# A change to a kernel

A Trainium2 kernel in Tile. Each change is traced through the code before it is run; then its result is given, and at the end why.

## The inputs

From the reference program:

~~~python
D_MODEL = 1024
BATCH = 1
SEQ = 256
DEPTH = 2
CTX_LEN = 256
GRID_W = 64
HEAD_DIM = 64
ROPE_BASE = 10000.0
EPS = 1e-6
BLOCK = 128
DIFF_HEADS = D_MODEL // (2 * HEAD_DIM)
DIFF_V_DIM = 2 * HEAD_DIM
HY_WIDTH = D_MODEL
HY_BANDS = 16
HY_EMB_DIM = 1 + 2 * HY_BANDS
HY_FF = 64
HY_FAST_DECAY = 0.3
HY_SLOW_DECAY = 1.5
HY_TARGET = 1e-2
SHORT_CONV = 3
SWA_Q_HEADS = D_MODEL // HEAD_DIM
SWA_KV_HEADS = 4
SWA_GROUP = SWA_Q_HEADS // SWA_KV_HEADS
WINDOW = 128
N_BRANCH = 3
N_EXPERTS = 16
D_EXPERT = 1024
CAPACITY_FACTOR = 2
IN_WIDTHS = (DIFF_HEADS * 2 * HEAD_DIM, DIFF_HEADS * 2 * HEAD_DIM, DIFF_HEADS * DIFF_V_DIM,
             3 * HY_WIDTH, SWA_Q_HEADS * HEAD_DIM, SWA_KV_HEADS * HEAD_DIM, SWA_KV_HEADS * HEAD_DIM,
             N_BRANCH * D_MODEL)
D_IN = sum(IN_WIDTHS)
kernel_name = "hybrid_diffattn_hyena_swa_ecmoe_dit"
_drawn_inputs = setup_inputs
def setup_inputs(seed: int = 0) -> dict:
    key = jax.random.key(seed)
    ks = jax.random.split(key, 28)
    D, L = D_MODEL, DEPTH
    def nrm(k, shape, s):
        return jax.random.normal(k, shape, jnp.float32) * s
    return {
        'x': nrm(ks[0], (BATCH, SEQ, D), 1.0),
        'c': nrm(ks[1], (BATCH, D), 1.0),
        'ctx': nrm(ks[2], (BATCH, CTX_LEN, D), 1.0),
        'c_ctx': nrm(ks[3], (D,), 1.0),
        'w_mod': nrm(ks[4], (L, D, 6 * D), 0.5 * D ** -0.5),
        'b_mod': nrm(ks[5], (L, 6 * D), 0.02),
        'norm1_g': 1.0 + nrm(ks[6], (L, D), 0.02),
        'norm2_g': 1.0 + nrm(ks[7], (L, D), 0.02),
        'w_in': nrm(ks[8], (L, D, D_IN), D ** -0.5),
        'diff_lambda': nrm(ks[9], (L, 4, HEAD_DIM), 0.1),
        'diff_subln_g': 1.0 + nrm(ks[10], (L, DIFF_V_DIM), 0.02),
        'hy_conv_w': nrm(ks[11], (L, SHORT_CONV, 3 * HY_WIDTH), SHORT_CONV ** -0.5),
        'hy_conv_b': nrm(ks[12], (L, 3 * HY_WIDTH), 0.02),
        'hy_ff_w1': nrm(ks[13], (L, HY_EMB_DIM, HY_FF), HY_EMB_DIM ** -0.5),
        'hy_ff_b1': nrm(ks[14], (L, HY_FF), 0.02),
        'hy_ff_w2': nrm(ks[15], (L, HY_FF, HY_FF), HY_FF ** -0.5),
        'hy_ff_b2': nrm(ks[16], (L, HY_FF), 0.02),
        'hy_ff_w3': nrm(ks[17], (L, HY_FF, 2 * HY_WIDTH), HY_FF ** -0.5),
        'hy_sin_freq': 1.0 + nrm(ks[18], (L, HY_FF), 0.02),
        'hy_bias': nrm(ks[19], (L, HY_WIDTH), 1.0),
        'swa_sink': nrm(ks[20], (L, SWA_Q_HEADS), 0.5),
        'w_branch': nrm(ks[21], (L, N_BRANCH, D, D), D ** -0.5),
        'w_out': nrm(ks[22], (L, D, D), D ** -0.5),
        'router_w': nrm(ks[23], (L, D, N_EXPERTS), D ** -0.5),
        'moe_w1': nrm(ks[24], (L, N_EXPERTS, D, D_EXPERT), D ** -0.5),
        'moe_w3': nrm(ks[25], (L, N_EXPERTS, D, D_EXPERT), D ** -0.5),
        'moe_w2': nrm(ks[26], (L, N_EXPERTS, D_EXPERT, D), D_EXPERT ** -0.5),
        'final_g': 1.0 + nrm(ks[27], (D,), 0.02),
    }
def setup_inputs(seed=0):
    import zlib
    import numpy as np
    out = dict(_drawn_inputs(seed))
    spreads = {}
    factors = {'norm1_g': 4.652,
     'norm2_g': 6.616,
     'diff_lambda': 6.986,
     'diff_subln_g': 64.0,
     'hy_conv_b': 4.914,
     'hy_ff_b1': 8.0,
     'hy_ff_b2': 8.0,
     'hy_sin_freq': 8.0,
     'swa_sink': 8.0,
     'final_g': 9.661}
    for name, (base, spread) in spreads.items():
        noise = np.random.default_rng([zlib.crc32(name.encode()), seed]).standard_normal(out[name].shape)
        drawn = base * np.exp(spread * noise) if base else spread * noise
        out[name] = __import__('jax').numpy.asarray(drawn.astype(out[name].dtype))
    for name, factor in factors.items():
        out[name] = (out[name] * factor).astype(out[name].dtype)
    return out
~~~

## The kernel

This version passes the check below. Parts that the changes do not touch are left out, as marked.

~~~python
import math
from collections import deque
from contextlib import ExitStack
import numpy as np
import concourse.bass as bass
import concourse.tile as tile
from concourse import mybir
from concourse._compat import with_exitstack
F32 = mybir.dt.float32
F32R = mybir.dt.float32r
BF = mybir.dt.bfloat16
I32 = mybir.dt.int32
AF = mybir.ActivationFunctionType
OP = mybir.AluOpType
AX = mybir.AxisListType
D = 1024
KT = 8
T = 256
L = 2
NE = 16
# ... lines 21 to 32 left out
def constants():
    f = np.float32
    ident = np.eye(128, dtype=f)
    tok = np.arange(T)
    row = (tok // GRID_W).astype(f)
# ... lines 38 to 54 left out
    fc, fs = np.cos(t[:, None] * w[None, :]), np.sin(t[:, None] * w[None, :])
# ... lines 56 to 61 left out
    emb = np.concatenate([tl.astype(np.float64), np.cos(a), -np.sin(a)], axis=-1).T.astype(f)
    dl = np.abs(np.linspace(math.log(1e-2) / 0.3, math.log(1e-2) / 1.5, D, dtype=f))
    dec = np.exp((-tl * dl).astype(np.float64)).astype(f)
# ... lines 65 to 72 left out
    def alloc(self, task=None):
# ... lines 74 to 81 left out
        self.arena, self.task, self.slab, self.i = arena, task, slab, i
# ... lines 83 to 101 left out
class Background:
    def __init__(self, width=4, rate=0.8):
        self.wait, self.live = deque(), deque()
        self.width, self.rate = width, rate
        self.credit = 0.0
        self.now = 0.0
        self.arena = Arena()
    def add(self, group, gen, need=0):
        self.wait.append(Task(group, gen, need))
# ... lines 111 to 118 left out
    def step(self, t):
        t0 = self.now
# ... lines 121 to 131 left out
    def pump(self, ns):
        self.credit = min(self.credit + ns * self.rate, 3000.0)
        self.start()
        if self.credit > 0:
            for t in self.live:
                if t.ready <= self.now:
                    self.step(t)
                    break
# ... lines 140 to 143 left out
    def drain(self, group):
        while any(t.group == group for t in (*self.live, *self.wait)):
            self.force()
# ... lines 147 to 149 left out
class Kernel:
    def __init__(self, ctx, tc, A, out, dbg=None, layers=L, stop=None):
        self.tc, self.nc, self.A, self.out, self.dbg = tc, tc.nc, A, out, dbg or {}
        self.layers, self.stop = layers, stop
        self.cnt = 0
        self.one = ctx.enter_context(tc.tile_pool(name="one", bufs=1))
# ... lines 156 to 159 left out
        self.bg = Background()
        self.Y, self.K = {}, {}
        self.flip = 0
    def sb(self, tag, shape, dt=F32, name="w"):
        self.cnt += 1
        return self.pool.tile(shape, dt, name=f"{name}_{self.cnt}", tag=tag, bufs=BUFS[tag])
    def keep(self, shape, dt=F32, name="k"):
        self.cnt += 1
        return self.one.tile(shape, dt, name=f"{name}_{self.cnt}")
    def bank(self, shape, tag="b"):
        self.cnt += 1
        return self.ps.tile(shape, F32, name=f"p_{self.cnt}", tag=tag, bufs={"b": 5, "d": 2, "m": 1}[tag])
    def tiny(self, n, dt=F32):
        return self.sb("t", [128, n], dt, "t")
    def mm(self, out, lhsT, rhs, start, stop, tiles=1):
        n = int(np.prod(out.shape[1:]))
        self.bg.now += max(56.0, n * (1.67 if lhsT.dtype == F32 else 0.42)) / tiles
        self.nc.tensor.matmul(out, lhsT=lhsT, rhs=rhs, start=start, stop=stop, skip_group_check=tiles > 1)
    def mm3(self, out, a, b, start, stop):
# ... lines 179 to 181 left out
        self.mm(out, al, bh, False, stop)
    def tr(self, out, in_):
        n = in_.shape[0]
        self.bg.now += 119.0
        self.nc.tensor.transpose(out, in_, self.ident[:n, :n])
    def acopy(self, out, in_, scale=1.0):
        self.nc.scalar.activation(out, in_, AF.Copy, scale=scale)
    def vcopy(self, out, in_):
        self.nc.vector.tensor_copy(out, in_)
    def copy(self, out, in_):
        self.flip ^= 1
        (self.acopy if self.flip else self.vcopy)(out, in_)
    def tt(self, out, a, b, op, eng=None):
        (eng or self.nc.vector).tensor_tensor(out=out, in0=a, in1=b, op=op)
    def stt(self, out, in0, scalar, in1, op0, op1):
        self.nc.vector.scalar_tensor_tensor(out=out, in0=in0, scalar=scalar, in1=in1, op0=op0, op1=op1)
# ... lines 198 to 203 left out
    def split(self, hi, lo, src, eng=None):
        self.acopy(hi, src)
        self.tt(lo, src, hi.bitcast(F32), OP.subtract, eng)
# ... lines 207 to 209 left out
    def rsqrt(self, out, ssum, n, inv):
# ... lines 211 to 220 left out
        for i in range(4):
# ... lines 222 to 225 left out
            self.stt(o, a, 1.5, y, OP.add, OP.mult)
            y = o
    def setup(self):
        nc, A = self.nc, self.A
        self.cst = self.keep([128, 672], name="cst")
        nc.scalar.dma_start(self.cst, A["cst"])
        self.ident = self.cst[:, 0:128]
# ... lines 233 to 235 left out
        cc = self.sb("a2", [16, 128], name="cc")
        nc.scalar.dma_start(cc[0:8], A["c"].rearrange("b (k p) -> (b k) p", p=128))
        nc.scalar.dma_start(cc[8:16], A["c_ctx"].rearrange("(k p) -> k p", p=128))
        xt = self.sb("a16", [128, 4, D], name="xtok")
        for i in range(2):
            nc.sync.dma_start(xt[:, i, :], A["x"][0, i * 128:(i + 1) * 128, :])
        for i in range(2):
            nc.sync.dma_start(xt[:, 2 + i, :], A["ctx"][0, i * 128:(i + 1) * 128, :])
        self.modc = [self.keep([128, 6, KT, 2], name=f"mod{l}") for l in range(L)]
        self.mod_raw = {}
        for i in range(4):
            t = self.sb("a16", [128, 2, 2 * D], name="wm0")
            nc.sync.dma_start(t, A["w_mod"][0].rearrange("(k p) n -> p k n", p=128)[:, 2 * i:2 * i + 2, 0:2 * D])
            for k in range(2):
                for v in range(2):
                    self.mod_raw[0, v, 2 * i + k] = t[:, k, v * D:(v + 1) * D]
        rows = []
        for l in range(L):
            ra = self.sb("a2", [128, 128], name="ra")
            rb = self.sb("a2", [128, 128], name="rb")
            r = 0
            for src in (A["b_mod"][l], A["norm1_g"][l], A["norm2_g"][l], A["hy_bias"][l], A["hy_conv_b"][l],
                        A["diff_subln_g"][l], A["final_g"]):
# ... lines 259 to 262 left out
            nc.scalar.dma_start(rb[0:72], A["hy_conv_w"][l].rearrange("j (k p) -> (j k) p", p=128))
            rows.append((ra, rb, r))
        lamr = self.sb("a2", [128, 512], name="lamr")
        nc.scalar.dma_start(lamr, A["diff_lambda"].rearrange("l a d -> (l a d)").partition_broadcast(128))
        self.sink = self.keep([128, 32], name="sink")
        self.nsink = self.keep([128, 32], name="nsink")
        nc.scalar.dma_start(self.sink, A["swa_sink"].rearrange("l h -> (l h)").partition_broadcast(128))
        hyr = self.sb("a1", [6, 64], name="hyr")
        for l in range(L):
            for j, n in enumerate(("hy_sin_freq", "hy_ff_b1", "hy_ff_b2")):
                nc.scalar.dma_start(hyr[l * 3 + j:l * 3 + j + 1], A[n][l:l + 1])
        self.wr = self.keep([128, L, KT, NE], name="wr")
        for l in range(L):
            nc.scalar.dma_start(self.wr[:, l], A["router_w"][l].rearrange("(k p) e -> p k e", p=128))
        st2 = self.sb("a4", [128, 640], name="st2")
        nc.scalar.dma_start(st2, A["cst2"])
        self.ones = self.keep([128, 128], name="ones")
        nc.vector.memset(self.ones, 1.0)
# ... lines 281 to 283 left out
        self.tr(p, cc)
        cT, th = self.tiny(16), self.tiny(16)
        self.vcopy(cT, p)
        nc.scalar.activation(th, cT, AF.Tanh, scale=0.5)
        self.stt(cT, th, 1.0, cT, OP.add, OP.mult)
# ... lines 289 to 292 left out
        xT = self.sb("a16", [128, KT, 512], name="xT")
        pss = self.bank([128, 4], "m")
        for k in range(KT):
            p = self.bank([128, 512])
            for i in range(4):
                self.tr(p[:, i * 128:(i + 1) * 128], xt[:, i, k * 128:(k + 1) * 128])
            self.copy(xT[:, k, :], p)
            self.sq_add(pss, xT[:, k, :], k, 4)
        self.xT = xT
        rinv = self.tiny(4)
        self.rsqrt(rinv, pss, 4, 1.0 / D)
        rb = self.bcast_rows(rinv, 4)
        self.spill = self.dram.tile([128, KT, 512], F32, name="spill")
        nc.gpsimd.dma_start(self.spill, xT)
        self.ts(self.nsink, self.sink, -1.0, None, OP.mult)
        self.tri = self.keep([128, 128], BF, name="tri")
        self.vcopy(self.tri, st2[:, 0:128])
        self.mask = self.keep([128, 2, 256], BF, name="mask")
        self.vcopy(self.mask.rearrange("p a b -> p (a b)"), st2[:, 128:640])
        self.identb = self.keep([128, 128], BF, name="identb")
        self.vcopy(self.identb, self.ident)
        self.prm = []
        for l in range(L):
            ra, rb_, r = rows[l]
            p = self.bank([128, 256])
            self.tr(p[:, 0:r], ra[0:r])
            self.tr(p[:, 128:200], rb_[0:72])
            q = self.keep([128, 200], name="prm")
            self.vcopy(q[:, 0:r], p[:, 0:r])
            self.vcopy(q[:, 128:200], p[:, 128:200])
# ... lines 323 to 326 left out
        self.tr(p[0:64, 0:6], hyr)
        self.hyc = self.keep([64, 6], name="hyc")
        self.vcopy(self.hyc, p[0:64, 0:6])
        lv = lamr.rearrange("p (l a d) -> p l a d", l=L, a=4)
        pr = self.sb("a2", [128, L, 2, 64], name="pr")
        self.tt(pr, lv[:, :, 0:4:2, :], lv[:, :, 1:4:2, :], OP.mult)
        sm = self.tiny(4)
        nc.vector.reduce_sum(sm.rearrange("p (l a) -> p l a", l=L), pr, axis=AX.X)
        ex = self.tiny(4)
        nc.scalar.activation(ex, sm, AF.Exp)
        self.nlam = self.keep([128, L], name="nlam")
        self.gsub = self.keep([128, L], name="gsub")
        for l in range(L):
            li = 0.8 - 0.6 * math.exp(-0.3 * l)
            self.stt(self.nlam[:, l:l + 1], ex[:, 2 * l + 1:2 * l + 2], -li, ex[:, 2 * l:2 * l + 1], OP.add, OP.subtract)
            self.ts(self.gsub[:, l:l + 1], self.prm[l]["subg"], 1.0 - li, None, OP.mult)
# ... lines 343 to 349 stand in the diff
    def sq_add(self, pss, x, k, nt):
        sq = self.sb("a2", [128, nt * 128], name="sq")
        self.nc.scalar.activation(sq, x, AF.Square)
        for i in range(nt):
            self.mm(pss[:, i:i + 1], sq[:, i * 128:(i + 1) * 128], self.ones[:, 0:1], k == 0 and i == 0, k == KT - 1 and i == nt - 1)
    def bcast_rows(self, r, nt):
        p = self.bank([128, nt * 128])
        for i in range(nt):
            dg = self.sb("a1", [128, 128], name="dg")
            self.ts(dg, self.ident, r[:, i:i + 1], None, OP.mult)
            self.mm(p[:, i * 128:(i + 1) * 128], self.ones, dg, True, True)
        rb = self.sb("a2", [128, nt * 128], name="rb")
        self.vcopy(rb, p)
        return rb
    def mod_load(self, l, v, k):
# ... lines 365 to 381 stand in the diff
            yield 2000.0
        p = self.bank([128, 2, 4, 32])
        for i in range(2):
            self.tr(p[:, i].rearrange("p c j -> p (c j)"), m[:, i * 128:(i + 1) * 128])
        o = self.modc[l][:, v].rearrange("p (c i) s -> p c i s", i=2)
        b = self.prm[l]["bmod"][:, v * 8:(v + 1) * 8].rearrange("p (c i) -> p c i", i=2)
        for i in range(2):
            self.tt(o[:, :, i, :], p[:, i, :, 0:2], b[:, :, i, None].to_broadcast([128, 4, 2]), OP.add)
        yield 0.0
    def mod_G(self, l, v):
        g = self.prm[l]["n1" if v == 1 else "n2"]
# ... lines 393 to 400 stand in the diff
                self.router_prep(0)
            if (l, v) == (1, 4):
                self.router_prep(1)
    def router_prep(self, l):
        if l == 0:
            self.gw, self.cr = {}, {}
        ns = 2 if l < L - 1 else 1
        gw = self.keep([128, ns, KT, NE], name="gw")
        cr = self.keep([128, ns, NE], name="cr")
        p = self.bank([128, ns, NE])
        for s in range(ns):
            self.tt(gw[:, s], self.wr[:, l], self.modc[l][:, 4, :, s:s + 1].to_broadcast([128, KT, NE]), OP.mult)
            for k in range(KT):
                sh = self.sb("a1", [128, 128], name="shb")
                self.ts(sh, self.ones, self.modc[l][:, 3, k, s:s + 1], None, OP.mult)
                self.mm(p[:, s], sh, self.wr[:, l, k, :], k == 0, k == KT - 1)
        self.vcopy(cr, p)
        self.gw[l], self.cr[l] = gw, cr
    def dft_consts(self):
        t = self.sb("a16", [128, 2, 4, 2, 256], F32R, name="dfth")
        for j in range(2):
            raw = self.sb("a4", [128, 2, 2, 256], name="dftr")
# ... lines 423 to 432 stand in the diff
        c1 = 6.28125
        c2 = float((np.array(2 * math.pi - c1, np.float32).view(np.uint32) & np.uint32(0xFFFFF000)).view(np.float32))
        c3 = 2 * math.pi - c1 - c2
# ... lines 436 to 470 stand in the diff
                    p = self.bank([128, W])
                    self.mm(p, z[:, tt * 128:(tt + 1) * 128], w3[:, d, :], True, True)
                    self.tt(h[d][:, tt, :], p, dec[:, tt, :], OP.mult)
# ... lines 474 to 485 stand in the diff
                hs = part(4 + j)
                if j == 0:
                    nc.vector.memset(h[1][0:1, 0, :], 0.0)
                self.tt(hs, h[0], h[1], op)
                hh = self.sb("a2", [128, 2, W], F32R, name="hh")
                hl = self.sb("a2", [128, 2, W], F32R, name="hl")
                self.split(hh, hl, hs)
                yield 3000.0
                dh, dl = self.dft[j]
                for ft in range(2):
                    p = self.bank([128, W])
                    for tt in range(2):
                        sl = slice(ft * 128, (ft + 1) * 128)
                        self.mm3(p, (dh[:, tt, sl], dl[:, tt, sl]), (hh[:, tt], hl[:, tt]), tt == 0, tt == 1)
                    self.tt(K[:, j, ft, c0:c0 + W], p, rn, OP.mult)
                    yield 0.0
        self.K[l] = K
    def make_h(self, rb, l, nt=512):
        hi = self.sb("a16", [128, KT, nt], F32R, name="hhi")
        lo = self.sb("a16", [128, KT, nt], F32R, name="hlo")
        m = self.modc[l]
        for k in range(KT):
            x = self.sb("a2", [128, nt], name="hx")
            self.tt(x, self.xT[:, k, :], rb, OP.mult)
            for s in range(2):
                v = x[:, s * 256:(s + 1) * 256]
                self.nc.scalar.activation(v, v, AF.Identity, bias=m[:, 0, k, s:s + 1], scale=m[:, 1, k, s:s + 1])
            self.split(hi[:, k, :], lo[:, k, :], x, self.nc.gpsimd if k % 2 else None)
# ... lines 514 to 518 left out
    def split_block(self, b):
        b.wh = self.sb("a4", [128, KT, 128], F32R, name="wh")
        b.wl = self.sb("a4", [128, KT, 128], F32R, name="wl")
        self.split(b.wh, b.wl, b.raw, self.nc.gpsimd)
# ... lines 523 to 527 left out
    def run_blocks(self, bl, nl, ahead=2):
        ns = 0
        for j, b in enumerate(bl):
# ... lines 531 to 540 left out
            for k in range(KT):
                t0 = self.bg.now
                self.mm3(p, (b.wh[:, k], b.wl[:, k]), (hi[:, k, 0:b.n], lo[:, k, 0:b.n]), k == 0, k == KT - 1)
                if k < KT - 1:
                    self.bg.pump(self.bg.now - t0)
            b.evac(p)
            self.bg.pump(self.bg.now - t0)
    def rope(self, raw, n=256):
        v = raw[:, 0:n]
        sh = self.sb("a1", [128, n], name="sh")
# ... lines 551 to 554 left out
    def turn(self, w, task):
        n = w.n
        p = self.bank([128, n, 128])
        for i in range(n):
            self.tr(p[:, i], w.ap[:, i * 128:(i + 1) * 128])
        w.drop()
        o = self.bg.arena.alloc(task)
# ... lines 562 to 564 left out
    def diff_task(self, l, h, q, k, vr, nq):
        return lambda task: self.diff_gen(task, l, h, q, k, vr, nq)
    def diff_gen(self, task, l, h, q, k, vr, nq):
        nc = self.nc
        ar = self.bg.arena
        p = self.bank([128, 4, 128])
        for i in range(4):
            self.tr(p[:, i], vr.ap[:, i * 128:(i + 1) * 128])
        vr.drop()
        vs = ar.alloc(task)
        vt = vs.v(4, 128)
        self.vcopy(vt, p)
        yield 2500.0
        y = self.sb("a2", [128, nq, 128], name="yd")
        ss = self.tiny(4)
        def scores(t):
            k0, n = (0, 512) if t < 2 else (256, 256)
            P, sm, nm = [], self.tiny(2), self.tiny(2)
            for m in range(2):
                p = self.bank([128, n])
                r = slice(m * 64, m * 64 + 64)
                self.mm(p, q.ap[r, t * 128:(t + 1) * 128], k.ap[r, k0:k0 + n], True, True)
                nc.vector.reduce_max(nm[:, m:m + 1], p, axis=AX.X, negate=True)
                e = ar.alloc(task)
# ... lines 589 to 596 left out
            self.stt(a, b, c, a, OP.mult, OP.add)
# ... lines 598 to 600 left out
        def pv(t, w):
            n, wt = w.n, w.v(w.n, 128)
            p = self.bank([128, 128])
            for i in range(n):
                self.mm(p, wt[:, i], vt[:, 4 - n + i], i == 0, i == n - 1)
            w.drop()
            self.vcopy(y[:, t], p)
            jk = self.sb("a1", [128, 128], name="jk")
            nc.scalar.activation(jk, y[:, t], AF.Square, accum_out=ss[:, t:t + 1])
        w0 = scores(0)
        yield 2500.0
        w1 = scores(1)
        yield 2500.0
        w0 = self.turn(w0, task)
        yield 2500.0
        w1 = self.turn(w1, task)
        pv(0, w0)
        yield 2000.0
        if nq == 4:
            w0 = scores(2)
            pv(1, w1)
            yield 1000.0
            w1 = scores(3)
            yield 4000.0
            w0 = self.turn(w0, task)
            w1 = self.turn(w1, task)
            yield 2500.0
# ... lines 628 to 631 left out
        for z in (q, k, vs):
            z.drop()
        yield 2000.0
        r = self.tiny(4)
        self.rsqrt(r[:, :nq], ss[:, :nq], nq, 1.0 / 128)
        self.tt(y, y, r[:, :nq, None].to_broadcast([128, nq, 128]), OP.mult)
        yield 4000.0
        p = self.bank([128, nq * 128])
        for i in range(nq):
            self.tr(p[:, i * 128:(i + 1) * 128], y[:, i])
        self.acopy(self.Y[l, 0][:, h], p, scale=self.gsub[:, l:l + 1])
        yield 0.0
    def swa_task(self, l, g, m, q, k, t, last):
        return lambda task: self.swa_gen(task, l, g, m, q, k, t, last)
    def swa_gen(self, task, l, g, m, q, k, t, last):
# ... lines 647 to 649 left out
        W = []
# ... lines 651 to 701 left out
    def hyena_gen(self, task, l, c, u3, ns):
# ... lines 703 to 712 left out
        uh = self.sb("a2", [128, 2, ns * 128], F32R, name="uh")
        ul = self.sb("a2", [128, 2, ns * 128], F32R, name="ul")
        pf = p.rearrange("p a s c -> p a (s c)")
# ... lines 716 to 730 left out
        for (ja, jb, op) in ((0, 1, OP.subtract), (1, 0, OP.add)):
            sa, sb = ar.alloc(task), ar.alloc(task)
# ... lines 733 to 736 left out
            yh = self.sb("a2", [128, 2, ns, 128], F32R, name="yh")
            yl = self.sb("a2", [128, 2, ns, 128], F32R, name="yl")
            self.split(yh, yl, a)
# ... lines 740 to 742 left out
        yield 8000.0
# ... lines 744 to 752 left out
        self.stt(uv, uv, self.prm[l]["hyb"][:, c:c + 1], p, OP.mult, OP.add)
# ... lines 754 to 756 left out
        yield 0.0
    def mixer(self, l):
        nc, A = self.nc, self.A
        full = l < L - 1
        nq = 4 if full else 2
        nt = nq * 128
        ns = nq // 2
        bl = []
        win = A["w_in"][l]
# ... lines 766 to 768 left out
        def add(srcs, hl, n, evac, pre=None):
            bl.append(Block(srcs, hl, n, evac, pre))
        def cols(w, c0, n=128):
            return [((slice(0, 128), slice(0, KT), slice(0, n)), w.rearrange("(k p) n -> p k n", p=128)[:, :, c0:c0 + n])]
        def newY(b):
            def f():
                self.Y[l, b] = self.sb("a16", [128, KT, nt], name="Y")
            return f
        def ev_q(key, n, scale):
            def f(p):
                r = self.bg.slot()
                self.acopy(r.ap[:, 0:n], p, scale=scale)
# ... lines 781 to 783 left out
        def pre_hy():
            self.bg.drain("filter")
            newY(1)()
        def pre_diff():
            newY(0)()
            for _ in range(2):
                self.bg.arena.grow(self.sb("a16", [128, 8, 512], name="arena"))
        def hyena_in():
            for c in range(KT):
                for j in range(3):
                    def ev_c(p, c=c, j=j):
                        st["u", j] = self.conv(l, p, j * 8 + c, ns)
                        if j == 2:
                            self.bg.add("hy", self.hyena_task(l, c, [st.pop(("u", i)) for i in range(3)], ns), 4)
                    add(cols(win, O_HY + j * D + c * 128), H, nt, ev_c, pre_hy if c == 0 and j == 0 else None)
        def diff_in():
            for h in range(NH):
                def ev_v(p, h=h):
                    vr = self.bg.slot()
                    self.acopy(vr.ap, p)
                    self.bg.add("diff", self.diff_task(l, h, st.pop("q"), st.pop("k"), vr, nq), 4)
                add(cols(win, O_DQ + h * 128), H, nt, ev_q("q", nt, 0.125), pre_diff if h == 0 else None)
                add(cols(win, O_DK + h * 128), H, 512, ev_q("k", 512, 1.0))
                add(cols(win, O_DV + h * 128), H, 512, ev_v)
        def branch(b, first, group):
            def pre():
                self.bg.drain(group)
                if full:
                    self.yb = tuple(self.sb("a16", [128, KT, nt], F32R, name="yb") for _ in range(2))
                else:
                    t = self.sb("a16", [128, 2, KT, nt], F32R, name="yb")
                    self.yb = (t[:, 0], t[:, 1])
                y = self.Y.pop((l, b))
                for k in range(KT):
                    self.split(self.yb[0][:, k], self.yb[1][:, k], y[:, k], nc.gpsimd if k % 2 else None)
            for j in range(KT):
                def ev_g(p):
                    g = self.bg.slot()
                    nc.scalar.activation(g.ap[:, 0:nt], p, AF.Tanh, scale=0.5)
                    st["g"] = g
                def ev_b(p, j=j):
                    sl = st.pop("g")
                    g = sl.ap[:, 0:nt]
                    if first and j == 0:
                        self.merged = self.sb("a16", [128, KT, nt], name="merged")
                    o = self.merged[:, j]
                    if first:
                        self.stt(o, g, 1.0, p, OP.add, OP.mult)
                    else:
                        self.stt(g, g, 1.0, p, OP.add, OP.mult)
                        self.tt(o, o, g, OP.add, nc.gpsimd)
                    sl.drop()
                add(cols(win, O_GT + b * D + j * 128), H, nt, ev_g, pre if j == 0 else None)
                w = A["w_branch"][l, b]
                if b < 2:
                    srcs = cols(w, j * 128)
                else:
                    v = w.rearrange("(g hh m d) n -> g hh d m n", g=2, hh=2, m=4)
                    srcs = [((slice(hh * 64, hh * 64 + 64), slice(g * 4, g * 4 + 4), slice(0, 128)),
                             v[g, hh][:, :, j * 128:(j + 1) * 128]) for g in range(2) for hh in range(2)]
                add(srcs, lambda: self.yb, nt, ev_b)
        def swa_in():
            for j in range(2):
                def ev_sv(p, j=j):
                    if j == 0:
                        self.svt = [self.sb("a2", [128, 4, 128], name="svt") for _ in range(2)]
                    vr = self.bg.slot()
                    self.acopy(vr.ap, p)
                    q = self.bank([128, 4, 128])
                    for i in range(4):
                        self.tr(q[:, i], vr.ap[:, i * 128:(i + 1) * 128])
                    vr.drop()
                    self.vcopy(self.svt[j], q)
                add(cols(win, O_SV + j * 128), H, 512, ev_sv)
            for g in range(2):
                def ev_sk(p, g=g):
                    r = self.sb("a2", [128, 512], name="sk")
                    self.acopy(r, p)
# ... lines 862 to 864 left out
                for m in range(4):
                    def ev_s(p, g=g, m=m):
                        ev_q("sq", nt, 0.125)(p)
                        q = st.pop("sq")
                        for t in range(nq):
                            self.bg.add("swa", self.swa_task(l, g, m, q, st["sk", g], t, t == nq - 1), 2)
                    add([((slice(0, 128), slice(0, KT), slice(hh * 64, hh * 64 + 64)),
                          cols(win, O_SQ + (g * 8 + hh * 4 + m) * 64, 64)[0][1]) for hh in range(2)], H, nt, ev_s)
# ... lines 873 to 878 left out
        def pre_out():
            if full:
                self.xT = self.sb("a16", [128, KT, 512], name="xT")
                nc.gpsimd.dma_start(self.xT, self.spill)
                self.mg = tuple(self.sb("a16", [128, KT, nt], F32R, name="mg") for _ in range(2))
            else:
                t = self.sb("a16", [128, 2, KT, nt], F32R, name="mg")
                self.mg = (t[:, 0], t[:, 1])
            for k in range(KT):
                hi, lo, m = self.mg[0][:, k], self.mg[1][:, k], self.merged[:, k]
                self.acopy(hi, m, scale=0.5)
                self.stt(lo, m, 0.5, hi.bitcast(F32), OP.mult, OP.subtract)
            self.bg.drain("mod")
# ... lines 892 to 905 stand in the diff
        ns = nq // 2
        M = 32 * ns
        NC = 128 // M
        N = D // NC
        nf = N // 128
        mod = self.modc[l]
        chunks = []
        for e in range(NE):
            for n in ("moe_w1", "moe_w3", "moe_w2"):
                for hf in range(2):
                    chunks.append(A[n][l, e].rearrange("(k p) n -> p k n", p=128)[:, hf * 4:hf * 4 + 4, :])
        self.mw = []
        self.mused = 0
        def fill(room):
            while len(self.mw) < min(len(chunks), self.mused + room):
                t = self.sb("a16", [128, 4, D], name="mw")
# ... lines 922 to 937 stand in the diff
            mb = m3[:, :, :, None].to_broadcast([128, 2, ns, NE])
            self.tt(aff, aff, mb, OP.subtract)
            nc.scalar.activation(aff, aff, AF.Exp)
# ... lines 941 to 952 stand in the diff
                xr = [x2[:, 0], x2[:, 1]]
            todo = [(t, hf) for t in range(nq) for hf in range(2)]
            def xrow():
                t, hf = todo.pop(0)
                p = self.bank([128, 4, 128])
                for k in range(4):
# ... lines 959 to 972 stand in the diff
            for i in range(2):
                self.tr(p[:, i], mk[:, i * 128:(i + 1) * 128])
            mt = self.sb("a1", [128, 2, E2], name="mt")
            mb16 = self.sb("a1", [128, 2, E2], BF, name="mb")
            self.vcopy(mt, p)
            self.vcopy(mb16, p)
            p = self.bank([128, 2, E2])
            self.mm(p[:, 0], self.tri, mb16[:, 0], True, True)
            self.mm(p[:, 1], self.onesb, mb16[:, 0], True, False)
            self.mm(p[:, 1], self.tri, mb16[:, 1], False, True)
            self.stt(mt, p, 1.0, mt, OP.add, OP.mult)
            while todo:
                xrow()
            S = [self.sb("a4", [128, 2, 512], F32R, name="S") for _ in range(ns)]
            xg, sgt, yS = {}, {}, {}
            def select(g):
                for s in range(ns):
                    for i in range(2):
                        o = S[s][:, i, g * 128:(g + 1) * 128].rearrange("p (e c) -> p e c", e=4)
                        self.tt(o, self.iota1[:, None, :].to_broadcast([128, 4, CAP]),
                                mt[:, i, s * NE + g * 4:s * NE + g * 4 + 4, None].to_broadcast([128, 4, CAP]), OP.is_equal)
            def gather(g):
                xg[g] = [self.sb("a4", [128, 4, 4, M], name="xg") for _ in range(2)]
                for k2 in range(4):
                    p = self.bank([128, 2, ns, 128])
                    for kk in range(2):
                        k = k2 * 2 + kk
                        for s in range(ns):
                            for i in range(2):
                                for h in range(2):
                                    self.mm(p[:, kk, s], xr[h][:, s * 2 + i, k * 128:(k + 1) * 128],
                                            S[s][:, i, g * 128:(g + 1) * 128], i == 0 and h == 0, i == 1 and h == 1)
                    for kk in range(2):
                        k = k2 * 2 + kk
                        for s in range(ns):
                            o = xg[g][k // 4][:, k % 4, :, s * 32:s * 32 + 32]
                            v = p[:, kk, s].rearrange("p (e c) -> p e c", e=4)
                            if s == 0:
                                nc.scalar.activation(o, v, AF.Identity, bias=mod[:, 3, k, s:s + 1], scale=mod[:, 4, k, s:s + 1])
                            else:
                                self.ts(o, v, mod[:, 4, k, s:s + 1], mod[:, 3, k, s:s + 1], OP.mult, OP.add)
            def back(g):
                p = self.bank([128, nq, 128])
                for s in range(ns):
                    for i in range(2):
                        sg = self.sb("a1", [128, 4, CAP], name="sg")
                        self.tt(sg, S[s][:, i, g * 128:(g + 1) * 128].bitcast(F32).rearrange("p (e c) -> p e c", e=4),
                                aff[:, i, s, g * 4:g * 4 + 4, None].to_broadcast([128, 4, CAP]), OP.mult)
                        self.tr(p[:, s * 2 + i], sg.rearrange("p e c -> p (e c)"))
                sgt[g] = self.sb("a2", [128, nq, 128], name="sgt")
# ... lines 1023 to 1034 stand in the diff
                    yS[g] = [self.sb("a4", [128, D], name="yS") for _ in range(ns)]
                st = lambda k: xg[g][k // 4][:, k % 4, j, :]
                w = self.mw[6 * e:6 * e + 6]
                a = self.bank([128, N])
                prod(a, st, w[0:2])
                s1 = self.sb("a2", [128, N], name="s1")
                nc.scalar.activation(s1, a, AF.Silu)
                b = self.bank([128, N])
                w = self.mw[6 * e:6 * e + 6]
                prod(b, st, w[2:4])
                self.tt(s1, s1, b, OP.mult)
                p = self.bank([128, nf, 128])
                for f in range(nf):
                    self.tr(p[:, f], s1[:, f * 128:(f + 1) * 128])
                aT = self.sb("a2", [128, nf, 128], name="aT")
                self.vcopy(aT, p)
                y = self.bank([128, N], "d")
                w = self.mw[6 * e:6 * e + 6]
                prod(y, lambda k: aT[:, k % nf, (k // nf) * M:(k // nf + 1) * M], w[4:6])
                for c in range(NC):
                    for s in range(ns):
                        self.copy(yS[g][s][j * 32:(j + 1) * 32, c * N:(c + 1) * N], y[c * M + s * 32:c * M + s * 32 + 32, :])
            def scatter(g):
                for k in range(KT):
                    p = self.bank([128, ns, 256], "d")
                    for s in range(ns):
                        self.mm(p[:, s], yS[g][s][:, k * 128:(k + 1) * 128],
                                sgt[g][:, 2 * s:2 * s + 2].rearrange("p i t -> p (i t)"), True, True)
                        sl = slice(s * 256, s * 256 + 256)
# ... lines 1064 to 1070 stand in the diff
            for g in range(1, 4):
                select(g)
            for e in range(NE):
                if e == NE - 1:
                    self.pss = self.bank([128, 4], "m")
                expert(e)
                g, j = divmod(e, 4)
# ... lines 1078 to 1095 stand in the diff
        self.rsqrt(r, self.pss, 4, 1.0 / D)
        return self.bcast_rows(r, 4)
    def final(self):
        nc = self.nc
        r = self.tiny(2)
        self.rsqrt(r, self.pss[:, 0:2], 2, 1.0 / D)
        for k in range(KT):
            v = self.xT[:, k, 0:256]
            self.acopy(v, v, scale=self.prm[0]["fin"][:, k:k + 1])
        for t in range(2):
            for hf in range(2):
                p = self.bank([128, 512])
                for k in range(4):
                    self.tr(p[:, k * 128:(k + 1) * 128], self.xT[:, hf * 4 + k, t * 128:(t + 1) * 128])
                o = self.sb("a2", [128, 512], name="o")
                if hf:
                    self.acopy(o, p, scale=r[:, t:t + 1])
# ... lines 1113 to 1115 left out
    def run(self):
        self.mod_raw = {}
# ... lines 1118 to 1121 left out
        self.bg.add("mod", lambda task: self.mod_rest())
        for l in range(L):
            fill, body = self.moe(l)
            last = bl[-KT]
            ev = last.evac
            def first(p, ev=ev, fill=fill):
                ev(p)
                fill(4)
# ... lines 1130 to 1132 left out
            if l < L - 1:
# ... lines 1134 to 1139 left out
def backbone(ctx, tc, A, out):
    Kernel(ctx, tc, A, out).run()
_INS = ["x", "c", "ctx", "c_ctx", "w_mod", "b_mod", "norm1_g", "norm2_g", "w_in", "diff_lambda", "diff_subln_g",
        "hy_conv_w", "hy_conv_b", "hy_ff_w1", "hy_ff_b1", "hy_ff_w2", "hy_ff_b2", "hy_ff_w3", "hy_sin_freq",
        "hy_bias", "swa_sink", "w_branch", "w_out", "router_w", "moe_w1", "moe_w3", "moe_w2", "final_g"]
def kernel(**inputs):
    import concourse.bacc as bacc
    from concourse.bass_utils import run_bass_kernel_spmd
    nc = bacc.Bacc("TRN2", target_bir_lowering=False, num_devices=1)
    arrays, A = {}, {}
    for name, a in [(n, inputs[n]) for n in _INS] + list(constants().items()):
        a = np.ascontiguousarray(a)
        arrays[f"in_{name}_dram"] = a
        A[name] = nc.dram_tensor(f"in_{name}_dram", a.shape, mybir.dt.from_np(a.dtype), kind="ExternalInput").ap()
    out = nc.dram_tensor("out_0_dram", (1, T, D), F32, kind="ExternalOutput").ap()
    with tile.TileContext(nc) as tc:
        backbone(tc, A, out)
    r = run_bass_kernel_spmd(nc, [arrays], core_ids=[0])
    return r.results[0]["out_0_dram"]
~~~

## The check

Each version is built for the chip and then run in the instruction-level simulator with its race detector on. The run must end, and the outputs must be finite and agree with the reference within bounds. A version can fail by a data race, a semaphore race, a deadlock, NaN or inf, wrong values, a read of memory that it has not written, or a refusal by the build. The simulator fills memory that was never written with NaN and refuses most reads of bytes that still belong to an earlier tile. Tile gives a tile its slot at its first write; tiles of one tag take their slots in the order in which the code first writes them, while other ready work may be reordered; a deadlock over slots is found when the kernel is built.

## Change 1, to the kernel above

~~~diff
--- before.py
+++ after.py
@@ -343,7 +343,7 @@
         self.dft_consts()
         self.bg.add("filter", lambda task: self.filter(0))
         for v in range(2):
-            for _ in self.mod_vec(0, v, False):
+            for _ in self.mod_vec(0, v, None, False):
                 pass
         self.mod_G(0, 1)
         return rb
@@ -365,17 +365,19 @@
         t = self.sb("a4", [128, D], name="wm")
         self.nc.sync.dma_start(t, self.A["w_mod"][l, k * 128:(k + 1) * 128, v * D:(v + 1) * D])
         self.mod_raw[l, v, k] = t
-    def mod_vec(self, l, v, pause=True):
+    def mod_vec(self, l, v, nxt=None, pause=True):
         acc = self.bank([128, 256], "m")
         for k in range(KT):
-            if (l, v, k) not in self.mod_raw:
-                self.mod_load(l, v, k)
-                yield 4000.0
             w = self.mod_raw.pop((l, v, k))
             for c in range(4):
                 self.mm(acc[c * 32:(c + 1) * 32, :], self.sc[:, k, :], w[:, c * 256:(c + 1) * 256], k == 0, k == KT - 1, 4)
+            if k < KT - 1:
+                if (l, v, k + 1) not in self.mod_raw:
+                    self.mod_load(l, v, k + 1)
+            elif nxt:
+                self.mod_load(*nxt, 0)
             if pause:
-                yield 8000.0
+                yield 5000.0
         m = self.sb("a1", [128, 256], name="mrow")
         self.vcopy(m, acc)
         if pause:
@@ -393,8 +395,11 @@
         m = self.modc[l][:, v]
         self.stt(m, m, 1.0, g[:, :, None].to_broadcast([128, KT, 2]), OP.add, OP.mult)
     def mod_rest(self):
-        for l, v in ((0, 2), (0, 3), (0, 4), (0, 5), (1, 0), (1, 1), (1, 2), (1, 3), (1, 4), (1, 5)):
-            yield from self.mod_vec(l, v)
+        vs = [(0, 2), (0, 3), (0, 4), (0, 5), (1, 0), (1, 1), (1, 2), (1, 3), (1, 4), (1, 5)]
+        self.mod_load(0, 2, 0)
+        yield 3000.0
+        for i, (l, v) in enumerate(vs):
+            yield from self.mod_vec(l, v, vs[i + 1] if i < len(vs) - 1 else None)
             if v in (1, 4):
                 self.mod_G(l, v)
             if (l, v) == (0, 4):
@@ -423,10 +428,8 @@
             self.nc.scalar.dma_start(raw, self.A["dft"][:, 2 * j:2 * j + 2])
             self.split(t[:, 0, 2 * j:2 * j + 2], t[:, 1, 2 * j:2 * j + 2], raw)
         self.dft = [(t[:, 0, j], t[:, 1, j]) for j in range(4)]
-    def sin_layer(self, p, l, j):
+    def sin_layer(self, p, l, j, a, n, z):
         f, b = self.hyc[:, l * 3:l * 3 + 1], self.hyc[:, l * 3 + j:l * 3 + j + 1]
-        a = self.sb("a1", [64, 256], name="arg")
-        n = self.sb("a1", [64, 256], name="rn")
         self.ts(a, p, b, f, OP.add, OP.mult)
         self.ts(n, a, 1.0 / (2.0 * math.pi), MAGIC, OP.mult, OP.add)
         self.ts(n, n, MAGIC, None, OP.subtract)
@@ -436,35 +439,37 @@
         for c in (c1, c2, c3):
             self.stt(a, n, -c, a, OP.mult, OP.add)
         self.ts(a, a, PI_IN, -PI_IN, OP.min, OP.max)
-        z = self.sb("a1", [64, 256], name="z")
         self.nc.scalar.activation(z, a, AF.Sin)
-        return z
     def filter(self, l):
         nc, A = self.nc, self.A
-        emb = self.sb("a1", [33, 256], name="emb")
-        nc.scalar.dma_start(emb, A["emb"])
-        w12 = self.sb("a1", [64, 2, 64], name="w12")
-        nc.scalar.dma_start(w12[0:33, 0], A["hy_ff_w1"][l])
-        nc.scalar.dma_start(w12[:, 1], A["hy_ff_w2"][l])
+        fs = self.sb("a16", [128, 8, 512], name="fs")
+        hs_ = fs.rearrange("p a (b c) -> p (a b) c", b=2)
+        def part(i):
+            return fs[:, i, :].rearrange("p (a c) -> p a c", a=2)
+        emb = hs_[0:33, 10]
+        w12 = hs_[0:64, 15, 0:128].rearrange("p (a c) -> p a c", a=2)
+        arg, rnd, z = hs_[0:64, 12], hs_[0:64, 13], hs_[0:64, 14]
+        W = 256
+        w3, dec = part(0)[0:64], part(1)
+        def load(c0):
+            nc.sync.dma_start(w3, A["hy_ff_w3"][l].rearrange("f (d c) -> f d c", d=2)[:, :, c0:c0 + W])
+            nc.sync.dma_start(dec, A["dec"].rearrange("(a p) c -> p a c", p=128)[:, :, c0:c0 + W])
+        nc.sync.dma_start(emb, A["emb"])
+        nc.sync.dma_start(w12[0:33, 0], A["hy_ff_w1"][l])
+        nc.sync.dma_start(w12[:, 1], A["hy_ff_w2"][l])
+        load(0)
+        yield 3000.0
         p = self.bank([128, 256])
         self.mm(p[0:64], w12[0:33, 0], emb, True, True)
-        z = self.sin_layer(p[0:64], l, 1)
+        self.sin_layer(p[0:64], l, 1, arg, rnd, z)
         yield 7000.0
         p = self.bank([128, 256])
         self.mm(p[0:64], w12[:, 1], z, True, True)
-        z = self.sin_layer(p[0:64], l, 2)
+        self.sin_layer(p[0:64], l, 2, arg, rnd, z)
         yield 7000.0
         K = self.sb("a16", [128, 2, 2, D], name="K")
-        W = 256
-        fs = self.sb("a16", [128, 8, 512], name="fs")
-        def part(i):
-            return fs[:, i, :].rearrange("p (a c) -> p a c", a=2)
         for hf in range(D // W):
             c0 = hf * W
-            w3 = part(0)[0:64]
-            nc.scalar.dma_start(w3, A["hy_ff_w3"][l].rearrange("f (d c) -> f d c", d=2)[:, :, c0:c0 + W])
-            dec = part(1)
-            nc.scalar.dma_start(dec, A["dec"].rearrange("(a p) c -> p a c", p=128)[:, :, c0:c0 + W])
             h = [part(2), part(3)]
             for tt in range(2):
                 for d in range(2):
@@ -474,12 +479,14 @@
                 yield 3000.0
             pn = self.bank([128, W])
             for i, (d, tt) in enumerate(((0, 0), (0, 1), (1, 0), (1, 1))):
-                ab = self.sb("a1", [128, W], name="ab")
+                ab = hs_[:, 12 if i % 2 else 15]
                 nc.scalar.activation(ab, h[d][:, tt, :], AF.Abs)
                 self.mm(pn, self.ones, ab, i == 0, i == 3)
                 if i % 2:
                     yield 2000.0
-            rn = self.sb("a1", [128, W], name="rn")
+            rn = hs_[:, 13]
+            if c0 + W < D:
+                load(c0 + W)
             self.ts(rn, pn, EPS, None, OP.add)
             nc.vector.reciprocal(rn, rn)
             for j, op in enumerate((OP.add, OP.subtract)):
@@ -892,14 +899,27 @@
             assert not self.bg.live and not self.bg.wait
             self.bg.arena = Arena()
             self.pss = self.bank([128, 4], "m")
+            self.plg = self.bank([128, 256])
         for j in range(KT):
             def ev_o(p, j=j):
                 for s in range(ns):
                     sl = slice(s * 256, s * 256 + 256)
                     self.stt(self.xT[:, j, sl], p[:, sl], self.modc[l][:, 2, j, s:s + 1], self.xT[:, j, sl], OP.mult, OP.add)
-                self.sq_add(self.pss, self.xT[:, j, 0:nt], j, nq)
+                self.bg.add("post", lambda task, j=j: self.post(l, j, ns))
             add(cols(A["w_out"][l], j * 128), lambda: self.mg, nt, ev_o, pre_out if j == 0 else None)
         return bl
+    def post(self, l, k, ns):
+        sq = self.sb("a2", [128, ns * 256], name="sq")
+        self.nc.scalar.activation(sq, self.xT[:, k, 0:ns * 256], AF.Square)
+        yield 2500.0
+        for s in range(ns):
+            self.mm(self.plg[32 * s:32 * s + NE], self.gw[l][:, s, k], self.xT[:, k, s * 256:(s + 1) * 256],
+                    k == 0, k == KT - 1, ns + 1)
+        n = 2 * ns
+        for i in range(n):
+            self.mm(self.pss[:, i:i + 1], sq[:, i * 128:(i + 1) * 128], self.ones[:, 0:1], k == 0 and i == 0,
+                    k == KT - 1 and i == n - 1)
+        yield 0.0
     def moe(self, l):
         nc, A = self.nc, self.A
         nq = 4 if l < L - 1 else 2
@@ -922,16 +942,21 @@
                 nc.sync.dma_start(t, chunks[len(self.mw)])
                 self.mw.append(t)
         def body():
+            self.bg.drain("post")
             xT = self.xT
             r = self.tiny(nq)
             self.rsqrt(r, self.pss[:, 0:nq], nq, 1.0 / D)
-            p = self.bank([128, nq, NE])
-            for t in range(nq):
-                for k in range(KT):
-                    self.mm(p[:, t], xT[:, k, t * 128:(t + 1) * 128], self.gw[l][:, t // 2, k], k == 0, k == KT - 1)
+            lg = self.sb("a1", [128, 256], name="lg")
+            for s in range(ns):
+                self.vcopy(lg[32 * s:32 * s + NE], self.plg[32 * s:32 * s + NE])
+            p = self.bank([128, 2, ns, NE])
+            for i in range(2):
+                for s in range(ns):
+                    z = slice(32 * s, 32 * s + NE)
+                    nc.tensor.transpose(p[:, i, s], lg[z, i * 128:(i + 1) * 128], self.ident[z, z])
             aff = self.sb("a1", [128, 2, ns, NE], name="aff")
             for t in range(nq):
-                self.stt(aff[:, t % 2, t // 2], p[:, t], r[:, t:t + 1], self.cr[l][:, t // 2], OP.mult, OP.add)
+                self.stt(aff[:, t % 2, t // 2], p[:, t % 2, t // 2], r[:, t:t + 1], self.cr[l][:, t // 2], OP.mult, OP.add)
             mx = self.tiny(nq)
             m3 = mx.rearrange("p (i s) -> p i s", i=2)
             nc.vector.reduce_max(m3, aff, axis=AX.X)
@@ -941,12 +966,6 @@
             nc.vector.reduce_sum(m3, aff, axis=AX.X)
             nc.vector.reciprocal(mx, mx)
             self.tt(aff, aff, mb, OP.mult)
-            E2 = ns * NE
-            p = self.bank([128, 256])
-            for i in range(2):
-                self.tr(p[0:E2, i * 128:(i + 1) * 128], aff[:, i].rearrange("p s e -> p (s e)"))
-            wk = self.sb("a1", [E2, 256], name="wk")
-            self.vcopy(wk, p[0:E2])
             xr = [self.sb("a16", [128, nq, D], F32R, name="xr") for _ in range(2)] if l < L - 1 else None
             if xr is None:
                 x2 = self.sb("a16", [128, 2, nq, D], F32R, name="xr")
@@ -959,14 +978,25 @@
                     self.tr(p[:, k], xT[:, hf * 4 + k, t * 128:(t + 1) * 128])
                 pf = p.rearrange("p a b -> p (a b)")
                 o = slice(hf * 512, hf * 512 + 512)
-                self.acopy(xr[0][:, t, o], pf, scale=r[:, t:t + 1])
-                self.stt(xr[1][:, t, o], pf, r[:, t:t + 1], xr[0][:, t, o].bitcast(F32), OP.mult, OP.subtract)
+                f = self.sb("a2", [128, 512], name="xf")
+                self.acopy(f, pf, scale=r[:, t:t + 1])
+                self.split(xr[0][:, t, o], xr[1][:, t, o], f, nc.gpsimd)
+            xrow()
+            xrow()
+            E2 = ns * NE
+            p = self.bank([128, 256])
+            for i in range(2):
+                self.tr(p[0:E2, i * 128:(i + 1) * 128], aff[:, i].rearrange("p s e -> p (s e)"))
+            wk = self.sb("a1", [E2, 256], name="wk")
+            self.vcopy(wk, p[0:E2])
             for _ in range(4):
                 m8 = self.tiny(8)
                 nc.vector.max(m8[0:E2], wk)
                 w2 = self.sb("a1", [E2, 256], name="wk")
                 nc.vector.match_replace(w2, m8[0:E2], wk, -1.0)
                 wk = w2
+            for _ in range(min(4, len(todo))):
+                xrow()
             mk = self.sb("a1", [E2, 256], name="mk")
             self.ts(mk, wk, 0.0, None, OP.is_lt)
             p = self.bank([128, 2, E2])
@@ -1023,12 +1053,14 @@
                 self.vcopy(sgt[g], p)
             def prod(out, st, ws):
                 for k in range(KT):
+                    t0 = self.bg.now
                     w = ws[k // 4]
                     for c in range(NC):
                         self.mm(out[c * M:(c + 1) * M, :], st(k), w[:, k % 4, c * N:(c + 1) * N], k == 0, k == KT - 1, NC)
                     if k % 4 == 3:
                         self.mused += 1
                         fill(room)
+                    self.bg.pump((self.bg.now - t0) * 0.25)
             def expert(e):
                 g, j = divmod(e, 4)
                 if j == 0:
@@ -1064,7 +1096,8 @@
                         self.stt(xT[:, k, sl], p[:, s], mod[:, 5, k, s:s + 1], xT[:, k, sl], OP.mult, OP.add)
                     if g == 3:
                         self.sq_add(self.pss, xT[:, k, 0:nq * 128], k, nq)
-            room = 5
+            room = 6
+            fill(room)
             select(0)
             gather(0)
             back(0)
@@ -1078,18 +1111,16 @@
                 if j == 2 and g < 3:
                     gather(g + 1)
                     back(g + 1)
-                    if g == 2:
-                        if l < L - 1:
-                            self.dft_consts()
-                            self.bg.add("filter", lambda task: self.filter(l + 1))
-                        else:
-                            room = 7
                 if j == 3:
                     scatter(g)
-                for _ in range(3):
-                    self.bg.pump(2000.0)
-                if e == NE - 2:
+                if l < L - 1 and e == 1:
+                    room = 3
+                if l < L - 1 and e == 3:
+                    self.dft_consts()
+                    self.bg.add("filter", lambda task: self.filter(l + 1))
+                if e == NE - 3:
                     self.bg.drain("filter")
+                    room = 5
         return fill, body
     def norm_next(self, l, nl):
         r = self.tiny(4)
~~~

### Trace

1. Hunks in order.
- setup: `mod_vec(0, v, None, False)`, new argument order only.
- `mod_vec`/`mod_rest`: "a4" loads `wm` are prefetched one k ahead; bank tag "m" as before.
- `sin_layer`/`filter`: emb, w12, arg, rnd, z, ab, rn move into slices of the "a16" tile `fs`; DMAs move to sync; `load(c0+W)` is prefetched.
- `pre_out`: new `self.plg`, tag "b", [128,256] fp32.
- `ev_o`/`post`: sum of squares and router logits become "post" background tasks writing `plg` and `pss`.
- moe `body`: drain "post", `lg` copy, transposes with `self.ident[z, z]`, `xrow` via a new "a2" tile `xf` and GpSimd, top-k block moved.
- `prod`: pumps background work between k steps.
- `room` goes 6, 3, 5; `dft_consts` and filter start at e == 3, drain at e == 13.

2. `mod_vec`. Is every popped key loaded? In setup keys (0,0,k) and (0,1,k) exist, so no load happens and `nxt` is None. `run` has `self.mod_raw = {}` first; setup refills it. In `mod_rest`, (0,2,0) is loaded; trip k=0 pops it and loads k=1; k=3 loads 4; k=7 loads (0,3,0). For (1,5), i=9 gives None. Each pop has its load, and at most two `wm` tiles are live.

3. `fs` map. `hs_` index i is half i%2 of part i//2, 256 columns each. Parts: 0 w3, 1 dec, 2 and 3 h, 4 and 5 `hs`. emb = index 10 (part 5), arg/rnd = 12/13 (part 6), z = 14, w12 = 15 (part 7).
- emb is read by the first matmul only, before part 5 is written at j=1.
- z is written by the first `Sin`, read by the second matmul, rewritten by the second `Sin`. It stays at index 14 for all four hf trips; ab uses 15, 12, 15, 12 and rn uses 13, so z is untouched.
- ab at 15 overwrites w12 after both small matmuls. ab for i=2 overwrites index 15 after the i=0 matmul read it, a dependency on the same tile.
- rn at 13 overwrites rnd, which is dead by then.
- `load(c0+W)` rewrites w3 and dec after the last `mm`/`tt` of the trip that read them; the Abs, hs and DFT steps read neither w3 nor dec. Trips c0 = 0, 256, 512 load the next; 768+256 < 1024 is false.
Every slice is written before its first read.

4. `post`, accumulation into `plg`. For l=0, s=0 writes partitions 0..15, s=1 writes 32..47, 256 columns each. Does s=1's start at k=0 clear s=0's bits? The Trainium skill, "PSUM — Partial Sum Buffer", states that a first matmul clears bits only on the quadrants it writes, and groups in different quadrants of a bank are independent. Quadrants 0 and 1 are distinct, so both sums survive. Both use contraction rows 0..127, so they are column tiles, not row tiles. `pss` keeps the one-start pattern: start only at k==0, i==0, columns disjoint.

5. Order of posts. Is k=0 issued first? Tasks are added j=0..7; each has a Square step and then ready time +2500. `pump` steps the first ready task in `live` order, and an earlier task became ready earlier, so k=0's matmuls come first under `pump`. `force` and `start` are left out, so the order under `drain` is not printed. `gw[l]` exists: `pre_out` drains "mod" before `plg` is taken, and `router_prep` runs inside it. `xT[:, k]` is written by `ev_o` before the task is added.

6. `plg` slot. It holds one of five "b" banks from the first post matmul to the `lg` copy. Meanwhile `run_blocks` takes a "d" bank per block, freed by `ev_o`, and no block waits on `plg`'s release in program order before body.

7. New transposes. `lg[0:16]` and `lg[32:48]` are written by `vcopy`, and only those rows are read. For l=0 the loop issues (i,s) = (0,0), (0,1), (1,0), (1,1):
`nc.tensor.transpose(p[:, i, s], lg[z, i * 128:(i + 1) * 128], self.ident[z, z])`.
With s=0 both operands start at partition 0 with 16 rows; with s=1 both start at partition 32. The Trainium skill, "TensorE: Matmul & The Clock Gate", states that a transpose is a matmul, that the row tile comes from the operands' start partition, and that matmuls on distinct row groups run concurrently, starting about 4 ns apart. So s=0 is row tile 0 and s=1 is row tile 32.
The output `p` is [128, 2, 2, 16] fp32, 256 bytes per partition: one bank. Every transpose writes all 128 partitions, at columns 0..15, 16..31, 32..47, 48..63. Adjacent writes from different row tiles therefore hit the same bank and the same quadrants.
What orders them? The columns are disjoint, so no data dependency exists, and two TensorE instructions get queue order only. The Trainium skill, "PSUM — Partial Sum Buffer", states that different row tiles may not write one bank at the same time, that software must synchronise them, and that such writes raise a collision. No line between the transposes waits; `lg` is complete for (1,0) and (1,1) once the first pair has run, so they issue back to back. Compare `scores`, where rows 0 and 64 each get their own `self.bank`. This is a bank conflict in layer 0's body, whatever the schedule. For l=1, ns=1 and only row tile 0 is used.

8. `aff` indexing. Token tile t: `pss` column i covers `sq[:, i*128:...]`, so t = 2s+i; `p[:, t % 2, t // 2]` is (i, s). Consistent.

9. `xrow`. ScalarE reads PSUM into `xf`; `split` has ScalarE write hi and GpSimd read `f` and hi, all SBUF, which is legal. l=0: 8 items, taken 2, 4, then 2; l=1: 4 items, taken 2, `min(4, 2)` = 2, none left.

10. Pumping in `prod`. Filter steps now issue inside open groups of `a`, `b`, `y`. Each filter bank is its own tile, so no start lands in an open bank. `pn` stays live across two yields beside `a` or `b`: within five slots. "post" is drained, and "mod" was drained.

11. "a16" slots. room=6 in layer 0 coincides with `xr` (2) and xT. From e=3, dft, fs and K join with room=3; room=5 returns after the drain with K and dft live. `BUFS` is left out, so the count cannot be formed; a slot deadlock at build time is possible but not shown. With room=3, `w[2:4]` is re-sliced after fills: at expert start mw holds 6e+3, after `prod(a)` 6e+5, after `prod(b)` 6e+7, enough each time.

12. Weighing. The slot count in step 11 would surface first but rests on unseen lines. Step 7 follows from printed lines on every schedule: alternating row tiles 0 and 32 writing one bank without a wait. The forecast is a PSUM bank conflict in layer 0's router transposes.

Verdict before the run: it fails with a data race (chance of passing: 30 in 100).

### Result

The version failed with a data race.

~~~text
PsumBankConflict: PSUM bank conflict (core 0): PE WRITE(p_1677_8812) and the earlier PE WRITE(p_1677_8812) both use PSUM bank 0, partitions 0-31, and nothing orders them: the earlier instruction is PE instruction #4757 and engine PE is only synchronized with PE instructions through #4756. PSUM collision: two Tensor Engine matmuls from different row tiles (stationary operands at SBUF partitions 0 and 32, tiling mode 32x128) write the same PSUM bank quadrant (partitions 0-127 and 0-127) without ordering. The PE array runs different row tiles of one tiling mode concurrently; on trn2 this is NRT error 1004 (PSUM_COLLISION) at 4 or more fp32 columns per matmul and silently wrong sums at 1-2 columns.
Prior Instruction I-8813 :  PE Matmult wait:S[DVE_49]>=1241 out=[dt.float32@p_1677_8812_set:[[64, 128], [1, 16]]] in=[dt.float32@cst_1_68_set:[[672, 16], [1, 16]], dt.float32@lg_1676_8809_set:[[256, 16], [1, 128]]] start_tensor_calc=True stop_tensor_calc=True is_transpose=True tile_size=(32, 128) tile_position=(0, 0) 
Current Instruction I-8814 :  PE Matmult wait:S[DVE_49]>=1242 out=[dt.float32@p_1677_8812_set+16:[[64, 128], [1, 16]]] in=[dt.float32@cst_1_68_set+21536:[[672, 16], [1, 16]], dt.float32@lg_1676_8809_set+8192:[[256, 16], [1, 128]]] start_tensor_calc=True stop_tensor_calc=True is_transpose=True tile_size=(32, 128) tile_position=(32, 0) 
~~~

## Trying a fix

Step 7 found this fault. I-8813 is the transpose for `(i, s) = (0, 0)`, row tile 0; I-8814 is `(0, 1)`, row tile 32, at `+16` columns of the same `p_1677_8812`. A repair must give each `s` its own bank, as `scores` does; no other printed place repeats the slip.

~~~diff
--- before.py
+++ after.py
@@ -950,12 +950,12 @@
             for s in range(ns):
                 self.vcopy(lg[32 * s:32 * s + NE], self.plg[32 * s:32 * s + NE])
-            p = self.bank([128, 2, ns, NE])
+            pl = [self.bank([128, 2, NE]) for _ in range(ns)]
             for i in range(2):
                 for s in range(ns):
                     z = slice(32 * s, 32 * s + NE)
-                    nc.tensor.transpose(p[:, i, s], lg[z, i * 128:(i + 1) * 128], self.ident[z, z])
+                    nc.tensor.transpose(pl[s][:, i], lg[z, i * 128:(i + 1) * 128], self.ident[z, z])
             aff = self.sb("a1", [128, 2, ns, NE], name="aff")
             for t in range(nq):
-                self.stt(aff[:, t % 2, t // 2], p[:, t % 2, t // 2], r[:, t:t + 1], self.cr[l][:, t // 2], OP.mult, OP.add)
+                self.stt(aff[:, t % 2, t // 2], pl[t // 2][:, t % 2], r[:, t:t + 1], self.cr[l][:, t // 2], OP.mult, OP.add)
             mx = self.tiny(nq)
             m3 = mx.rearrange("p (i s) -> p i s", i=2)
~~~

Each bank now receives transposes from one row tile only, for which queue order suffices. Layer 0 holds two router banks beside `plg`, three of the five "b" slots, and "post" is drained by then, so a slot deadlock is unlikely. Layer 1 keeps one. The run stopped before the expert loop, so the new pumping in `prod`, the `fs` slices or the values could still show a hidden fault; the printed lines suggest none. Chance of passing: 82 in 100.

The patched version passed the check.

The run confirms that one bank per `s` removes the conflict and that the rest of change 1 passes with it; the patched version was not run on a chip. The patch cures the fault: no wait is added and no part of the change is given up, only one more "b" bank is used in layer 0. The sentence before the patch that a repair must give each `s` its own bank is too strict: a wait that orders the writes of the two row tiles would also remove the conflict. The forecast's three slots are an upper bound: `pl[1]` is first written after the second `lg` copy, the last read of `plg`.

## Why change 1 failed

The deciding rule is in the Trainium skill, "PSUM — Partial Sum Buffer": queue order suffices between TensorE writes except across row tiles of one tiling mode, which may not write one bank and quadrant at the same time unless software orders them. Before the change, the router matmuls contracted over all 128 partitions, so every write to `p` came from the same full-height row tile and queue order was enough.

A chip would be harmed: the message reports error 1004 at 4 or more fp32 columns per matmul, and these transposes write 16.

The trace in hindsight. Step 7 decided it, and it holds.

Steps 5 and 11 rested on left-out lines (`force`, `start`, `BUFS`). The kernel built, so no slot deadlock arose; the patched version keeps both places unchanged and passed.

To carry over. When a change adds matmuls or transposes whose operands start at different SBUF partitions (0 and 32 here), check whether their outputs share a PSUM bank and quadrant. Disjoint columns of one tile give no ordering between row tiles; different row tiles of one tiling mode that write the same quadrants need separate banks, a wait or an explicit drain.
